# A change to a kernel

A Trainium2 kernel in Tile. Each change is traced through the code before it is run; then its result is given, and at the end why.

## The inputs

From the reference program:

~~~python
D_MODEL = 2048
BATCH = 1
SEQ = 512
DEPTH = 1
MIX_WIDTH = D_MODEL
FOURIER_HEAD_DIM = 128
FOURIER_HEADS = (MIX_WIDTH // 2) // FOURIER_HEAD_DIM
FOURIER_WIDTH = FOURIER_HEADS * FOURIER_HEAD_DIM
GMLP_HEAD_DIM = 128
GMLP_HEADS = (MIX_WIDTH - FOURIER_WIDTH) // GMLP_HEAD_DIM
GMLP_WIDTH = GMLP_HEADS * GMLP_HEAD_DIM
CHUNK = 128
IN_WIDTH = FOURIER_WIDTH + 2 * GMLP_WIDTH
D_FF = (-(-8 * D_MODEL // (3 * 256))) * 256
EPS = 1e-6
kernel_name = "hybrid_fnet_gmlp_encoder_block"
_drawn_inputs = setup_inputs
def setup_inputs(seed: int = 0) -> dict:
    key = jax.random.key(seed)
    ks = jax.random.split(key, 16)
    f32 = jnp.float32
    L = DEPTH
    x = jax.random.normal(ks[0], (BATCH, SEQ, D_MODEL), f32)
    norm_mix = 1.0 + 0.02 * jax.random.normal(ks[1], (L, D_MODEL), f32)
    w_in = jax.random.normal(ks[2], (L, D_MODEL, IN_WIDTH), f32) * D_MODEL ** -0.5
    w_fourier = jax.random.normal(ks[3], (L, FOURIER_HEADS, FOURIER_HEAD_DIM, FOURIER_HEAD_DIM), f32) * FOURIER_HEAD_DIM ** -0.5
    sgu_norm = 1.0 + 0.02 * jax.random.normal(ks[4], (L, GMLP_WIDTH), f32)
    w_spatial = jax.random.normal(ks[5], (L, GMLP_HEADS, CHUNK, CHUNK), f32) * CHUNK ** -0.5
    b_spatial = 1.0 + 0.02 * jax.random.normal(ks[6], (L, GMLP_HEADS, CHUNK), f32)
    w_out = jax.random.normal(ks[7], (L, MIX_WIDTH, D_MODEL), f32) * MIX_WIDTH ** -0.5
    norm_ffn = 1.0 + 0.02 * jax.random.normal(ks[8], (L, D_MODEL), f32)
    w_gate = jax.random.normal(ks[9], (L, D_MODEL, D_FF), f32) * D_MODEL ** -0.5
    w_up = jax.random.normal(ks[10], (L, D_MODEL, D_FF), f32) * D_MODEL ** -0.5
    w_down = jax.random.normal(ks[11], (L, D_FF, D_MODEL), f32) * D_FF ** -0.5
    norm_final = 1.0 + 0.02 * jax.random.normal(ks[12], (D_MODEL,), f32)
    return {"x": x, "norm_mix": norm_mix, "w_in": w_in, "w_fourier": w_fourier,
            "sgu_norm": sgu_norm, "w_spatial": w_spatial, "b_spatial": b_spatial,
            "w_out": w_out, "norm_ffn": norm_ffn, "w_gate": w_gate, "w_up": w_up,
            "w_down": w_down, "norm_final": norm_final}
def setup_inputs(seed=0):
    import zlib
    import numpy as np
    out = dict(_drawn_inputs(seed))
    spreads = {}
    factors = {'norm_mix': 3.354,
     'sgu_norm': 24.09,
     'b_spatial': 22.946,
     'norm_ffn': 13.978,
     'norm_final': 8.474}
    for name, (base, spread) in spreads.items():
        noise = np.random.default_rng([zlib.crc32(name.encode()), seed]).standard_normal(out[name].shape)
        drawn = base * np.exp(spread * noise) if base else spread * noise
        out[name] = __import__('jax').numpy.asarray(drawn.astype(out[name].dtype))
    for name, factor in factors.items():
        out[name] = (out[name] * factor).astype(out[name].dtype)
    return out
~~~

## The kernel

This version passes the check below.

~~~python
import math
from contextlib import ExitStack
import numpy as np
import concourse.bass as bass
import concourse.tile as tile
from concourse import mybir
from concourse._compat import with_exitstack
F32 = mybir.dt.float32
F32R = mybir.dt.float32r
BF16 = mybir.dt.bfloat16
AF = mybir.ActivationFunctionType
ALU = mybir.AluOpType
P = 128
D = 2048
S = 512
KT = D // P
NT = S // P
HEADS = 8
GW = HEADS * P
DFF = 5632
FT = DFF // P
EPS = 1e-6
U = 1024
GATE_AT = 2
WARM = 10
GELU_C = math.sqrt(2.0 / math.pi)
H = S // 2
QUADS = 10
@with_exitstack
def encoder_block(ctx, tc, a, out):
    nc = tc.nc
    mm = nc.tensor.matmul
    ctx.enter_context(tc.manual_schedule(engines={mybir.EngineType.SP}))
    const = ctx.enter_context(tc.tile_pool(name="const", bufs=1))
    wpool = ctx.enter_context(tc.tile_pool(name="w", bufs=3))
    hpool = ctx.enter_context(tc.tile_pool(name="h", bufs=2 * KT))
    spool = ctx.enter_context(tc.tile_pool(name="s", bufs=25))
    small = ctx.enter_context(tc.tile_pool(name="small", bufs=2))
    psum = ctx.enter_context(tc.tile_pool(name="ps", bufs=8, space=bass.MemoryType.PSUM))
    def bank(name):
        return psum.tile([P, S], F32, tag="ps", name=name)
    def slot(name, dtype=F32, shape=(P, U)):
        return spool.tile(list(shape), dtype, tag="s", name=name)
    def htile(name):
        return hpool.tile([P, S], F32R, tag="h", name=name)
    def weights(src, name, pieces=1):
        raw = wpool.tile([P, U], F32, tag="raw", name=f"raw_{name}")
        hi = wpool.tile([P, U], F32R, tag="hi", name=f"hi_{name}")
        lo = wpool.tile([P, U], F32R, tag="lo", name=f"lo_{name}")
        for i in range(pieces):
            c = slice(i * U // pieces, (i + 1) * U // pieces)
            nc.sync.dma_start(raw[:, c], src[:, c])
            if pieces > 1 and i == 0:
                nc.sync.dma_start(xrs[0][:, 1, :], a["xT"][0][:, 1, :])
            nc.scalar.copy(hi[:, c], raw[:, c])
            nc.vector.tensor_sub(lo[:, c], raw[:, c], hi[:, c])
        return hi, lo
    def mm3(ps, lhs, rhs, first, last):
        mm(ps, lhs[0], rhs[0], start=first, stop=False)
        mm(ps, lhs[0], rhs[1], start=False, stop=False)
        mm(ps, lhs[1], rhs[0], start=False, stop=last)
    g_mix = const.tile([P, KT], F32, name="g_mix")
    ones = const.tile([P, P], F32, name="ones")
    nc.vector.memset(ones, 1.0)
    ps = bank("warm")
    for _ in range(WARM):
        mm(ps[:, :P], ones, ones, start=True, stop=True)
    ident = const.tile([P, P], F32, name="ident")
    eps = const.tile([P, 1], F32, name="eps")
    nc.vector.memset(eps, EPS)
    g_sgu = const.tile([P, HEADS], F32, name="g_sgu")
    g_ffn = const.tile([P, KT], F32, name="g_ffn")
    def rsqrt(dst, ssq, scale, shape, name):
        n = shape[1]
        if n == S:
            w, x = slot(f"rsq_{name}", F32, (P, 2, S)), slot(f"rst_{name}", F32, (P, S))
            var, r, t = w[:, 0, :], w[:, 1, :], x
        else:
            w = small.tile([P, 3 * n], F32, tag=f"rsq{n}", name=f"rsq_{name}")
            var, r, t = w[:, :n], w[:, n : 2 * n], w[:, 2 * n :]
        nc.scalar.activation(t, ssq, AF.Sqrt, bias=eps, scale=scale)
        nc.vector.tensor_scalar(var, ssq, scale, EPS, op0=ALU.mult, op1=ALU.add)
        nc.vector.reciprocal(r, t)
        nc.vector.tensor_mul(var, var, r)
        nc.vector.tensor_add(var, var, t)
        nc.vector.reciprocal(r, var)
        nc.vector.tensor_scalar_mul(dst, r, 2.0)
    hT = []
    acc = slot("acc", F32, (P, S))
    xrs = {0: slot("xr0", F32, (P, 2, S))}
    nc.sync.dma_start(xrs[0][:, 0, :], a["xT"][0][:, 0, :])
    nc.sync.dma_start(g_mix, a["norm_mix"])
    def load_h(k):
        if k % 2 == 0 and k:
            xrs[k // 2] = slot(f"xr{k}", F32, (P, 2, S))
            nc.sync.dma_start(xrs[k // 2], a["xT"][k // 2])
        xr = xrs[k // 2][:, k % 2, :]
        hi, lo = htile(f"hhi{k}"), htile(f"hlo{k}")
        g = g_mix[:, k : k + 1]
        nc.scalar.mul(hi, xr, g)
        nc.vector.scalar_tensor_tensor(lo, xr, g, hi, op0=ALU.mult, op1=ALU.subtract)
        hT.append((hi, lo))
        if k == 0:
            nc.scalar.activation(acc, xr, AF.Square)
        else:
            sq = slot(f"sq{k}", F32, (P, S))
            nc.scalar.activation(sq, xr, AF.Square)
            nc.gpsimd.tensor_tensor(out=acc, in0=acc, in1=sq, op=ALU.add)
    def by_token(pss, units, nk, lhs, name, per_k=None, then=()):
        then = dict(then)
        for kk in range(nk // 2):
            hi, lo = weights(units[kk], f"{name}_{kk}", 2 if per_k is not None and kk == 0 else 1)
            for j in range(2):
                k = 2 * kk + j
                if per_k is not None:
                    per_k(k)
                h = lhs(k)
                c = slice(j * S, (j + 1) * S)
                for m in range(NT):
                    t = slice(m * P, (m + 1) * P)
                    mm3(pss[m], (h[0][:, t], h[1][:, t]), (hi[:, c], lo[:, c]), k == 0, k == nk - 1)
            for work in then.get(kk, ()):
                work()
    def by_feature(ps, units, nk, rhs, name):
        per = U // P
        for kk in range(nk // per):
            hi, lo = weights(units[kk], f"{name}_{kk}")
            for j in range(per):
                k = kk * per + j
                c = slice(j * P, (j + 1) * P)
                mm3(ps, (hi[:, c], lo[:, c]), rhs(k), k == 0, k == nk - 1)
    def split(src, dst):
        nc.scalar.copy(dst[0], src)
        nc.vector.tensor_sub(dst[1], src, dst[0])
    def pair(name, width=U):
        if width == U:
            return slot(name + "_hi", F32R), slot(name + "_lo", F32R)
        t = slot(name, F32R, (P, 2, S))
        return t[:, 0, :], t[:, 1, :]
    rstd = const.tile([P, NT], F32, name="rstd")
    rstdB = const.tile([P, S], F32, name="rstdB")
    yf = []
    def fourier_evacuate(pss, n, scaled):
        at = slot(f"a{n}a", F32, (P, 2, S)), slot(f"a{n}b", F32, (P, 2, S))
        av = [at[m // 2][:, m % 2, :] for m in range(NT)]
        for m in range(NT):
            if scaled:
                nc.scalar.mul(av[m], pss[m], rstd[:, m : m + 1])
            elif m % 2:
                nc.scalar.copy(av[m], pss[m])
            else:
                nc.vector.tensor_copy(av[m], pss[m])
        return av
    cls, cs, X = [None, None], [None, None], {}
    def fourier_classes(av, n, scaled):
        if not scaled:
            for m in range(NT):
                nc.vector.tensor_scalar_mul(av[m], av[m], rstd[:, m : m + 1])
        tmp = slot(f"at{n}", F32, (P, 2, S))
        e, o = tmp[:, 0, :], tmp[:, 1, :]
        c = slot(f"ac{n}a", F32, (P, 2, S)), slot(f"ac{n}b", F32, (P, 2, S))
        u, v, y0, y2 = c[0][:, 0, :], c[0][:, 1, :], c[1][:, 0, :], c[1][:, 1, :]
        nc.vector.tensor_sub(u, av[0], av[2])
        nc.vector.tensor_sub(v, av[1], av[3])
        nc.vector.tensor_add(e, av[0], av[2])
        nc.vector.tensor_add(o, av[1], av[3])
        nc.vector.tensor_add(y0, e, o)
        nc.vector.tensor_sub(y2, e, o)
        cls[n] = []
        for i, y in enumerate((u, v, y0, y2)):
            p = pair(f"cls{n}_{i}", S)
            split(y, p)
            cls[n].append(p)
    def both(x, c):
        return x[0][:, c], x[1][:, c]
    def head_columns(h):
        return slice((h % 4) * P, (h % 4 + 1) * P)
    def fourier_tokens(h):
        u, v, y0, y2 = (both(x, head_columns(h)) for x in cls[h // 4])
        ps = bank(f"dft{h}")
        b = ps.rearrange("p (b c) -> p b c", c=P)[:, 0::3, :]
        for i, (st, lo_) in enumerate(((u, 0), (v, 256))):
            mm3(b, st, both(par["tab"], slice(lo_, lo_ + 256)), i == 0, i == 1)
        b = ps.rearrange("p (b c) -> p b c", c=64)[:, 2::3, :]
        mm3(b, y2, both(par["tab"], slice(640, 768)), True, True)
        mm3(ps[:, 192:320], y0, both(par["tab"], slice(512, 640)), True, True)
        X[h] = pair(f"X{h}", S)
        split(ps, X[h])
    def fourier_features(h):
        c = head_columns(h)
        E, O = bank(f"E{h}"), bank(f"O{h}")
        mm3(E[:, :258], both(cs[h // 4][0], c), both(X[h], slice(0, 258)), True, True)
        mm3(O[:, :256], both(cs[h // 4][1], c), both(X[h], slice(256, 512)), True, True)
        w = slot(f"ey{h}", F32, (P, 2, S))
        Es, y = w[:, 0, :], w[:, 1, :]
        nc.scalar.copy(Es[:, :258], E[:, :258])
        for sign, op in ((1, ALU.add), (-1, ALU.subtract)):
            d = y[:, 1::4] if sign > 0 else y[:, 511::-4]
            nc.vector.tensor_tensor(d, Es[:, 0:128], O[:, 128:256], op=op)
            d = y[:, 2:256:4] if sign > 0 else y[:, 510:256:-4]
            nc.vector.tensor_tensor(d, Es[:, 128:192], O[:, 64:128], op=op)
            d = y[:, 4:256:4] if sign > 0 else y[:, 508:256:-4]
            nc.vector.tensor_tensor(d, Es[:, 193:256], O[:, 1:64], op=op)
        nc.vector.tensor_copy(y[:, 0::256], Es[:, 192:257:64])
        Y = pair(f"yf{h}", S)
        split(y, Y)
        yf.append(Y)
    par = {}
    def load_tables():
        par["tab"], par["wf"] = slot("tab"), slot("wf")
        nc.sync.dma_start(par["tab"], a["tables"])
        nc.sync.dma_start(par["wf"], a["w_fourier"])
    def split_tables():
        for k in ("tab", "wf"):
            raw, par[k] = par[k], pair(k + "s")
            split(raw, par[k])
    def fourier_weights(n):
        cs[n] = []
        for i in range(2):
            ps = bank(f"cs{n}_{i}")
            w = both(par["wf"], slice(n * S, (n + 1) * S))
            mm3(ps, both(par["tab"], slice(768 + i * P, 896 + i * P)), w, True, True)
            p = pair(f"csw{n}_{i}", S)
            split(ps, p)
            cs[n].append(p)
    def token_squares():
        ps = bank("ssq")
        for m in range(NT):
            mm(ps[:, m : m + 1], acc[:, m * P : (m + 1) * P], ones[:, 0:1], start=True, stop=True)
        rsqrt(rstd, ps[:, :NT], 1.0 / D, [P, NT], "mix")
    def token_squares_everywhere():
        ps = bank("ssqB")
        mm(ps, ones, acc, start=True, stop=True)
        rsqrt(rstdB, ps, 1.0 / D, [P, S], "mixB")
    def load_small():
        nc.sync.dma_start(ident, a["ident"])
        nc.sync.dma_start(g_sgu, a["sgu_norm"])
        nc.sync.dma_start(g_ffn, a["norm_ffn"])
    def load_spatial():
        par["wsp"], par["bB"] = slot("wsp"), slot("bB")
        nc.gpsimd.dma_start(par["wsp"], a["w_spatial"])
        nc.gpsimd.dma_start(par["bB"], a["b_spatial"].partition_broadcast(P))
    def split_spatial():
        raw, par["wsp"] = par["wsp"], pair("wsps")
        split(raw, par["wsp"])
    pss = [bank(f"a0_{m}") for m in range(NT)]
    by_token(pss, a["w_a"][0], KT, lambda k: hT[k], "a0", load_h, {5: [load_tables], 6: [load_small]})
    av0 = fourier_evacuate(pss, 0, False)
    pss = [bank(f"a1_{m}") for m in range(NT)]
    by_token(
        pss,
        a["w_a"][1],
        KT,
        lambda k: hT[k],
        "a1",
        then={
            1: [token_squares, split_tables],
            3: [lambda: fourier_classes(av0, 0, False)],
            5: [lambda: fourier_weights(0)],
            6: [lambda: fourier_weights(1)],
        },
    )
    av1 = fourier_evacuate(pss, 1, True)
    fourier_classes(av1, 1, True)
    def gelu2(z, s, dst):
        nc.vector.tensor_scalar(s, s, GELU_C * 0.044715, GELU_C, op0=ALU.mult, op1=ALU.add)
        nc.gpsimd.tensor_tensor(out=s, in0=s, in1=z, op=ALU.mult)
        nc.scalar.activation(s, s, AF.Tanh)
        nc.vector.scalar_tensor_tensor(dst, s, 1.0, z, op0=ALU.add, op1=ALU.mult)
    v2 = [slot(f"v2_{m}") for m in range(NT)]
    vss = const.tile([P, NT, 2], F32, name="vss")
    def tokens(h):
        return lambda: fourier_tokens(h)
    def features(h):
        return lambda: fourier_features(h)
    thens = (
        {0: [tokens(0)], **{h: [tokens(h), features(h - 1)] for h in range(1, HEADS)}},
        {0: [features(HEADS - 1)], 3: [token_squares_everywhere], 4: [load_spatial], 6: [split_spatial]},
    )
    for n in range(2):
        pss = [bank(f"v{n}_{m}") for m in range(NT)]
        by_token(pss, a["w_v"][n], KT, lambda k: hT[k], f"v{n}", then=thens[n])
        for m in range(NT):
            t = slot(f"vt{n}_{m}", F32, (P, 2, S))
            z, s = t[:, 0, :], t[:, 1, :]
            nc.scalar.mul(z, pss[m], rstd[:, m : m + 1])
            nc.scalar.activation(s, z, AF.Square)
            d = v2[m][:, n * S : (n + 1) * S]
            gelu2(z, s, d)
            nc.scalar.activation(s, d, AF.Square, accum_out=vss[:, m, n : n + 1])
    vsum = const.tile([P, NT], F32, name="vsum")
    nc.vector.tensor_add(vsum, vss[:, :, 0], vss[:, :, 1])
    vr = const.tile([P, NT], F32, name="vr")
    rsqrt(vr, vsum, 0.25 / GW, [P, NT], "sgu")
    nc.vector.tensor_scalar_mul(vr, vr, 0.5)
    vn = []
    for m in range(NT):
        hi, lo = pair(f"vn{m}")
        nc.scalar.mul(hi, v2[m], vr[:, m : m + 1])
        nc.vector.scalar_tensor_tensor(lo, v2[m], vr[:, m : m + 1], hi, op0=ALU.mult, op1=ALU.subtract)
        vn.append((hi, lo))
    sv = [t.rearrange("p (a b) -> p a b", b=S) for t in v2]
    def spatial(h):
        ps = bank(f"sv{h}")
        c = slice(h * P, (h + 1) * P)
        for n in range(NT):
            mm3(ps[:, n * P : (n + 1) * P], both(vn[n], c), both(par["wsp"], c), True, True)
        b = par["bB"][:, c].unsqueeze(1).to_broadcast([P, NT, P])
        nc.vector.scalar_tensor_tensor(
            sv[h // 2][:, h % 2, :].rearrange("p (n c) -> p n c", c=P),
            ps.rearrange("p (n c) -> p n c", c=P),
            g_sgu[:, h : h + 1],
            b,
            op0=ALU.mult,
            op1=ALU.add,
        )
    yg = []
    us = []
    def gate(h):
        z = us[h]
        nc.vector.scalar_tensor_tensor(z, z, 0.5, sv[h // 2][:, h % 2, :], op0=ALU.mult, op1=ALU.mult)
        Y = pair(f"yg{h}", S)
        split(z, Y)
        yg.append(Y)
    for h in range(HEADS):
        ps = bank(f"u{h}")
        by_feature(ps, a["w_u"][h], KT, lambda k: hT[k], f"u{h}")
        t = slot(f"ut{h}", F32, (P, 2, S))
        z, s = t[:, 0, :], t[:, 1, :]
        nc.vector.tensor_mul(z, ps, rstdB)
        nc.scalar.activation(s, z, AF.Square)
        gelu2(z, s, z)
        us.append(z)
        if h == GATE_AT:
            for i in range(HEADS):
                spatial(i)
            for i in range(h):
                gate(i)
        if h >= GATE_AT:
            gate(h)
    mix = yf + yg
    x2 = [[slot(f"x2_{m}_{i}") for i in range(2)] for m in range(NT)]
    def load_x(i):
        for m in range(NT):
            nc.sync.dma_start(x2[m][i], a["x"][m * P : (m + 1) * P, i * U : (i + 1) * U])
    def x2c(m, n):
        return x2[m][n // 2][:, (n % 2) * S : (n % 2 + 1) * S]
    xss = const.tile([P, NT, 4], F32, name="xss")
    h2 = []
    def transposes(n):
        for i in range(4):
            c = 4 * n + i
            ps = bank(f"xt{c}")
            for m in range(NT):
                nc.tensor.transpose(ps[:, m * P : (m + 1) * P], x2c(m, n)[:, i * P : (i + 1) * P], ident)
            hi, lo = htile(f"h2hi{c}"), htile(f"h2lo{c}")
            g = g_ffn[:, c : c + 1]
            nc.scalar.mul(hi, ps, g)
            nc.vector.scalar_tensor_tensor(lo, ps, g, hi, op0=ALU.mult, op1=ALU.subtract)
            h2.append((hi, lo))
    def squares(m, n, dst):
        j = small.tile([P, S], BF16, tag="sq", bufs=1, name=f"xsq{m}_{n}")
        nc.scalar.activation(j, x2c(m, n), AF.Square, accum_out=dst)
    for n in range(4):
        pss = [bank(f"o{n}_{m}") for m in range(NT)]
        by_token(pss, a["w_out"][n], KT, lambda k: mix[k], f"o{n}", then={4: [lambda: load_x(n)]} if n < 2 else {})
        for m in range(NT):
            nc.vector.tensor_add(x2c(m, n), pss[m], x2c(m, n))
            squares(m, n, xss[:, m, n : n + 1])
        transposes(n)
    xs = const.tile([P, NT], F32, name="xs")
    nc.vector.tensor_reduce(xs, xss, axis=mybir.AxisListType.X, op=ALU.add)
    rstd2 = const.tile([P, NT], F32, name="rstd2")
    rsqrt(rstd2, xs, 1.0 / D, [P, NT], "ffn")
    rg = rstdB
    def ffn_scales():
        ps = bank("rstd2B")
        for m in range(NT):
            dg = small.tile([P, P], F32, tag="dg", name=f"dg{m}")
            nc.vector.tensor_scalar_mul(dg, ident, rstd2[:, m : m + 1])
            mm(ps[:, m * P : (m + 1) * P], ones, dg, start=True, stop=True)
        nc.vector.tensor_copy(rg, ps)
    fss = const.tile([P, NT, 4], F32, name="fss")
    act = [None] * FT
    class Item:
        load = prep = run = out = late = staticmethod(lambda: None)
        def split_weights(self, raw, name):
            self.hi = wpool.tile([P, U], F32R, tag="hi", name=f"hi_{name}")
            self.lo = wpool.tile([P, U], F32R, tag="lo", name=f"lo_{name}")
            split(raw, (self.hi, self.lo))
    class RawUnit(Item):
        def __init__(self, src, name):
            self.src, self.name = src, name
        def load(self):
            self.raw = wpool.tile([P, U], F32, tag="raw", name=f"raw_{self.name}")
            nc.sync.dma_start(self.raw, self.src)
        def prep(self):
            self.split_weights(self.raw, self.name)
    pgu = {}
    acts = {}
    class GateUp(RawUnit):
        def __init__(self, f, up, kk):
            self.f, self.up, self.kk = f, up, kk
            super().__init__(a["w_up" if up else "w_gate"][f][kk], f"{'up' if up else 'g'}{f}_{kk}")
        def run(self):
            f, per = self.f, U // P
            if self.kk == 0:
                pgu[self.up] = bank(f"{'up' if self.up else 'g'}{f}")
            for j in range(per):
                k = self.kk * per + j
                c = slice(j * P, (j + 1) * P)
                mm3(pgu[self.up], (self.hi[:, c], self.lo[:, c]), h2[k], k == 0, k == KT - 1)
        def out(self):
            if self.kk == 0:
                return
            f = self.f
            if not self.up:
                if f == 0:
                    ffn_scales()
                if f % 2 == 0:
                    acts[f // 2] = slot(f"act{f // 2}", F32, (P, 2, S))
                self.z = acts[f // 2][:, f % 2, :]
                self.s = small.tile([P, S], F32, tag="act", bufs=1, name=f"s{f}")
                nc.vector.tensor_mul(self.z, pgu[0], rg)
                nc.scalar.activation(self.s, self.z, AF.Tanh, scale=0.5)
                pgu["gate"] = self
            else:
                s, z = pgu["gate"].s, pgu["gate"].z
                nc.vector.scalar_tensor_tensor(s, pgu[1], 0.5, rg, op0=ALU.mult, op1=ALU.mult)
                nc.vector.tensor_mul(z, z, s)
        def late(self):
            if self.kk and not self.up:
                nc.vector.scalar_tensor_tensor(self.z, self.s, 1.0, self.z, op0=ALU.add, op1=ALU.mult)
    ORDER = (1, 2, 5, 6, 3, 7, 4)
    usum = [slot(f"u{np_}", F32, (P, 2, S)) for np_ in range(2)]
    for np_ in range(2):
        nc.gpsimd.memset(usum[np_], 0.0)
    def out_block(k, t, np_):
        return x2c(2 * (k // 10 - 1) + t, 2 * np_ + k % 10 - 1)
    PRODUCTS = {}
    class Product(Item):
        def __init__(self, q, np_, i):
            self.q, self.np_, self.i, self.name = q, np_, i, f"{q}_{np_}_{i}"
        def load(self):
            k = {1: 11, 2: 21, 5: 12, 6: 22}.get(self.i)
            if k:
                r = PRODUCTS.setdefault((self.q, self.np_), {})
                r[k] = slot(f"w{k}_{self.q}_{self.np_}")
                nc.sync.dma_start(r[k], a["w_down"][2 * self.q + k // 10 - 1][2 * self.np_ + k % 10 - 1])
        def prep(self):
            i, r = self.i, PRODUCTS[self.q, self.np_]
            A1, A2 = acts[2 * self.q], acts[2 * self.q + 1]
            A11, A21, A12, A22 = A1[:, :, :H], A1[:, :, H:], A2[:, :, :H], A2[:, :, H:]
            if i == 5:
                r["x"] = slot(f"x{self.name}", F32, (P, 2, H))
                nc.vector.tensor_sub(r["x"], A21, A22)
            elif i == 6:
                nc.vector.tensor_sub(r["x"], r["x"], A11)
            elif i == 3:
                nc.vector.tensor_add(r["x"], r["x"], A12)
            elif i == 7:
                nc.vector.tensor_sub(r["x"], A11, A21)
            x = {1: A11, 2: A12, 4: A22}.get(i, r.get("x"))
            self.X = slot(f"X{self.name}", F32R, (P, 2, 2, H))
            if i == 5:
                nc.vector.tensor_add(r[11], r[11], r[12])
            elif i == 6:
                nc.vector.tensor_add(r[11], r[11], r[22])
            elif i == 7:
                nc.vector.tensor_add(r[12], r[12], r[22])
            elif i == 4:
                nc.vector.tensor_add(r[11], r[11], r[21])
            split(x, (self.X[:, 0], self.X[:, 1]))
            self.split_weights(r[{1: 11, 2: 21, 5: 11, 6: 11, 3: 22, 7: 12, 4: 11}[i]], f"d{self.name}")
        def run(self):
            i, r = self.i, PRODUCTS[self.q, self.np_]
            more = i in (2, 3)
            if not more:
                r["ps"] = [bank(f"d{self.name}_{t}") for t in range(2)]
                if i == 5:
                    r["ps5"] = r["ps"]
            elif i == 3:
                r["ps"] = r["ps5"]
            X = self.X
            self.ps = r["ps"]
            for j in range(2):
                c = slice(j * S, (j + 1) * S)
                hi, lo = self.hi[:, c], self.lo[:, c]
                for t in range(2):
                    l, p = slice(t * P, (t + 1) * P), self.ps[t]
                    mm(p, X[:, 0, j, l], hi, start=j == 0 and not more, stop=False, skip_group_check=True)
                    mm(p, X[:, 0, j, l], lo, start=False, stop=False, skip_group_check=True)
                    mm(p, X[:, 1, j, l], hi, start=False, stop=j == 1, skip_group_check=True)
        def out(self):
            i, np_ = self.i, self.np_
            for t in range(2):
                if i in (1, 6):
                    d = usum[np_][:, t, :]
                else:
                    d = out_block({2: 11, 5: 22, 3: 12, 7: 21, 4: 21}[i], t, np_)
                nc.vector.tensor_add(d, self.ps[t], d)
                if i == 7:
                    d = out_block(22, t, np_)
                    nc.vector.tensor_sub(d, d, self.ps[t])
    class Fold(Item):
        def __init__(self, np_):
            self.np_ = np_
        def out(self):
            for t in range(2):
                for k in (12, 21, 22):
                    d = out_block(k, t, self.np_)
                    nc.vector.tensor_tensor(d, d, usum[self.np_][:, t, :], op=ALU.add if k == 21 else ALU.subtract)
    fr = const.tile([P, NT], F32, name="fr")
    fs = const.tile([P, NT], F32, name="fs")
    rest = []
    def down(i, m, n, w):
        ps = bank(f"l{i}_{m}_{n}")
        for j in range(2):
            c = slice(j * S, (j + 1) * S)
            mm3(ps, both(rest[2 * i + j], slice(m * P, (m + 1) * P)), (w.hi[:, c], w.lo[:, c]), j == 0, j == 1)
        return ps
    class Last(RawUnit):
        def __init__(self, n):
            self.n = n
            super().__init__(a["w_down"][FT // 2 - 2][n], f"dk{n}")
        def run(self):
            self.ps = [down(0, m, self.n, self) for m in range(NT)]
        def out(self):
            tails[self.n].prep()
            for m in range(NT):
                nc.vector.tensor_add(x2c(m, self.n), self.ps[m], x2c(m, self.n))
    class Tail(RawUnit):
        def __init__(self, n):
            super().__init__(a["w_down"][FT // 2 - 1][n], f"dl{n}")
        def prep(self):
            self.hi, self.lo = pair(self.name)
            split(self.raw, (self.hi, self.lo))
            load_unit()
    class Split(Item):
        def __init__(self, i):
            self.i = i
        def out(self):
            for f in range(2):
                p = pair(f"al{self.i}_{f}", S)
                split(acts[FT // 2 - 2 + self.i][:, f, :], p)
                rest.append(p)
    items = []
    pending = []
    for q in range(FT // 4):
        for i in range(16):
            items.append(GateUp(4 * q + i // 4, i // 2 % 2, i % 2))
            if i > 0 and pending:
                items.append(pending.pop(0))
            if q == QUADS and i in (8, 14):
                items.append(Split(0) if i == 8 else Fold(0))
        pending = [Product(q, np_, i) for np_ in range(2) for i in ORDER]
    items += [Fold(1), Split(1)]
    items += [Last(n) for n in range(4)]
    tails = [Tail(n) for n in range(4)]
    units = [x for x in items if isinstance(x, RawUnit)]
    units[-1:] = [tails[0], units[-1], *tails[1:]]
    def load_unit():
        if units:
            units.pop(0).load()
    def drive(items, lead=8):
        for _ in range(3):
            load_unit()
        works = [x for x in items if not isinstance(x, (Split, Fold))]
        loaded = set()
        for x in works[:2]:
            yield x
            load_unit()
        behind = []
        k = 0
        for x in items:
            if x in works:
                if k + 2 < len(works):
                    y = works[k + 2]
                    y.prep()
                    if isinstance(y, RawUnit):
                        load_unit()
                for y in works[k : k + lead]:
                    if isinstance(y, Product) and y not in loaded:
                        y.load()
                        loaded.add(y)
                k += 1
            for y in behind:
                y.late()
            x.run()
            x.out()
            behind = [x]
    ENG = mybir.EngineType
    with tc.manual_schedule(engines={ENG.SP, ENG.PE, ENG.DVE, ENG.Activation, ENG.Pool}):
        for x in drive(items):
            x.prep()
    gB = [slot(f"gB{i}") for i in range(2)]
    for i in range(2):
        nc.sync.dma_start(gB[i], a["norm_final"][:, i * U : (i + 1) * U].partition_broadcast(P))
    for m in range(NT):
        o = [slot(f"o{m}_{i}") for i in range(2)]
        oc = [o[n // 2][:, (n % 2) * S : (n % 2 + 1) * S] for n in range(4)]
        for n in range(4):
            nc.vector.tensor_add(x2c(m, n), down(1, m, n, tails[n]), x2c(m, n))
            squares(m, n, fss[:, m, n : n + 1])
            final = m == NT - 1 and n == 3
            (nc.vector if final else nc.gpsimd).tensor_tensor(
                out=oc[n], in0=x2c(m, n), in1=gB[n // 2][:, (n % 2) * S : (n % 2 + 1) * S], op=ALU.mult
            )
        r = fr[:, m : m + 1]
        nc.vector.tensor_reduce(fs[:, m : m + 1], fss[:, m, :], axis=mybir.AxisListType.X, op=ALU.add)
        rsqrt(r, fs[:, m : m + 1], 1.0 / D, [P, 1], f"fin{m}")
        for n in range(4):
            if n % 2:
                nc.scalar.mul(oc[n], oc[n], r)
            else:
                nc.vector.tensor_scalar_mul(oc[n], oc[n], r)
            nc.sync.dma_start(out[m * P : (m + 1) * P, n * S : (n + 1) * S], oc[n])
def tables():
    p = np.arange(P)[:, None]
    def cs(k):
        x = 2.0 * np.pi * ((p * np.asarray(k)[None, :]) % S) / S
        return np.cos(x), np.sin(x)
    c1, s1 = cs(4 * np.arange(128) + 1)
    c2, s2 = cs(4 * np.arange(64) + 2)
    c0, _ = cs(4 * np.arange(65))
    _, s0 = cs(4 * np.arange(1, 64))
    x = 2.0 * np.pi * ((p * np.arange(P)[None, :]) % P) / P
    cols = [c1, -s1, -s1, -c1, c0, -s0, c2, -s2, np.cos(x) / 256.0, np.sin(x) / 256.0]
    return np.ascontiguousarray(np.concatenate(cols, axis=1).astype(np.float32))
def lay_out(inputs):
    i = {k: np.asarray(v) for k, v in inputs.items()}
    per = U // P
    def rows(w):
        k, n = w.shape
        w = w.reshape(k // 256, 2, P, n // S, S)
        return w.transpose(3, 0, 2, 1, 4).reshape(n // S, k // 256, P, U)
    def cols(w):
        k, n = w.shape
        w = w.reshape(k // U, per, P, n // P, P)
        return w.transpose(3, 0, 2, 1, 4).reshape(n // P, k // U, P, U)
    w_in = i["w_in"][0]
    a = {
        "x": i["x"][0],
        "xT": i["x"][0].T.reshape(KT // 2, 2, P, S).transpose(0, 2, 1, 3),
        "norm_mix": i["norm_mix"][0].reshape(KT, P).T,
        "w_a": rows(w_in[:, :GW]),
        "w_u": cols(w_in[:, GW : 2 * GW]),
        "w_v": rows(w_in[:, 2 * GW :]),
        "w_fourier": i["w_fourier"][0].transpose(1, 0, 2).reshape(P, GW),
        "sgu_norm": i["sgu_norm"][0].reshape(HEADS, P).T,
        "w_spatial": i["w_spatial"][0].transpose(2, 0, 1).reshape(P, GW),
        "b_spatial": i["b_spatial"].reshape(1, GW),
        "w_out": rows(i["w_out"][0]),
        "norm_ffn": i["norm_ffn"][0].reshape(KT, P).T,
        "w_gate": cols(i["w_gate"][0]),
        "w_up": cols(i["w_up"][0]),
        "w_down": rows(i["w_down"][0]).transpose(1, 0, 2, 3),
        "norm_final": i["norm_final"].reshape(1, D),
        "tables": tables(),
        "ident": np.eye(P, dtype=np.float32),
    }
    return {k: np.ascontiguousarray(v) for k, v in a.items()}
def kernel(**inputs):
    import concourse.bacc as bacc
    from concourse.bass_utils import run_bass_kernel_spmd
    nc = bacc.Bacc("TRN2", target_bir_lowering=False, num_devices=1)
    arrays = {f"in_{k}": v for k, v in lay_out(inputs).items()}
    aps = {
        k[3:]: nc.dram_tensor(k, v.shape, mybir.dt.from_np(v.dtype), kind="ExternalInput").ap()
        for k, v in arrays.items()
    }
    out = nc.dram_tensor("out_dram", (S, D), F32, kind="ExternalOutput").ap()
    with tile.TileContext(nc) as tc:
        encoder_block(tc, aps, out)
    r = run_bass_kernel_spmd(nc, [arrays], core_ids=[0])
    return r.results[0]["out_dram"].reshape(1, S, D)
~~~

## The check

Each version is built for the chip and then run in the instruction-level simulator with its race detector on. The run must end, and the outputs must be finite and agree with the reference within bounds. A version can fail by a data race, a semaphore race, a deadlock, NaN or inf, wrong values, a read of memory that it has not written, or a refusal by the build. The simulator fills memory that was never written with NaN and refuses most reads of bytes that still belong to an earlier tile. Tile gives a tile its slot at its first write; tiles of one tag take their slots in the order in which the code first writes them, while other ready work may be reordered; a deadlock over slots is found when the kernel is built.

## Change 1, to the kernel above

~~~diff
--- before.py
+++ after.py
@@ -26,6 +26,7 @@
 GELU_C = math.sqrt(2.0 / math.pi)
 H = S // 2
 QUADS = 10
+FIRST, BLOCKS = 4, 20
 @with_exitstack
 def encoder_block(ctx, tc, a, out):
     nc = tc.nc
@@ -34,7 +35,8 @@
     const = ctx.enter_context(tc.tile_pool(name="const", bufs=1))
     wpool = ctx.enter_context(tc.tile_pool(name="w", bufs=3))
     hpool = ctx.enter_context(tc.tile_pool(name="h", bufs=2 * KT))
-    spool = ctx.enter_context(tc.tile_pool(name="s", bufs=25))
+    spool = ctx.enter_context(tc.tile_pool(name="s", bufs=26))
+    dram = ctx.enter_context(tc.tile_pool(name="dram", bufs=1, space=bass.MemoryType.DRAM))
     small = ctx.enter_context(tc.tile_pool(name="small", bufs=2))
     psum = ctx.enter_context(tc.tile_pool(name="ps", bufs=8, space=bass.MemoryType.PSUM))
     def bank(name):
@@ -345,6 +347,7 @@
             nc.sync.dma_start(x2[m][i], a["x"][m * P : (m + 1) * P, i * U : (i + 1) * U])
     def x2c(m, n):
         return x2[m][n // 2][:, (n % 2) * S : (n % 2 + 1) * S]
+    xd = dram.tile([NT, 2, P, U], F32, name="xd")
     xss = const.tile([P, NT, 4], F32, name="xss")
     h2 = []
     def transposes(n):
@@ -358,9 +361,9 @@
             nc.scalar.mul(hi, ps, g)
             nc.vector.scalar_tensor_tensor(lo, ps, g, hi, op0=ALU.mult, op1=ALU.subtract)
             h2.append((hi, lo))
-    def squares(m, n, dst):
+    def squares(m, n, dst, of=None):
         j = small.tile([P, S], BF16, tag="sq", bufs=1, name=f"xsq{m}_{n}")
-        nc.scalar.activation(j, x2c(m, n), AF.Square, accum_out=dst)
+        nc.scalar.activation(j, (of or x2c)(m, n), AF.Square, accum_out=dst)
     for n in range(4):
         pss = [bank(f"o{n}_{m}") for m in range(NT)]
         by_token(pss, a["w_out"][n], KT, lambda k: mix[k], f"o{n}", then={4: [lambda: load_x(n)]} if n < 2 else {})
@@ -368,6 +371,9 @@
             nc.vector.tensor_add(x2c(m, n), pss[m], x2c(m, n))
             squares(m, n, xss[:, m, n : n + 1])
         transposes(n)
+        if n % 2:
+            for m in range(NT):
+                nc.gpsimd.dma_start(xd[m, n // 2], x2[m][n // 2])
     xs = const.tile([P, NT], F32, name="xs")
     nc.vector.tensor_reduce(xs, xss, axis=mybir.AxisListType.X, op=ALU.add)
     rstd2 = const.tile([P, NT], F32, name="rstd2")
@@ -381,7 +387,8 @@
             mm(ps[:, m * P : (m + 1) * P], ones, dg, start=True, stop=True)
         nc.vector.tensor_copy(rg, ps)
     fss = const.tile([P, NT, 4], F32, name="fss")
-    act = [None] * FT
+    ad = dram.tile([FT // 2, P, 2, S], F32, name="ad")
+    cs_ = {}
     class Item:
         load = prep = run = out = late = staticmethod(lambda: None)
         def split_weights(self, raw, name):
@@ -398,6 +405,9 @@
             self.split_weights(self.raw, self.name)
     pgu = {}
     acts = {}
+    def keep(p):
+        if p < FT // 2 - 2:
+            nc.gpsimd.dma_start(ad[p], acts.pop(p))
     class GateUp(RawUnit):
         def __init__(self, f, up, kk):
             self.f, self.up, self.kk = f, up, kk
@@ -428,20 +438,131 @@
                 s, z = pgu["gate"].s, pgu["gate"].z
                 nc.vector.scalar_tensor_tensor(s, pgu[1], 0.5, rg, op0=ALU.mult, op1=ALU.mult)
                 nc.vector.tensor_mul(z, z, s)
+                if f % 2:
+                    keep(f // 2)
         def late(self):
             if self.kk and not self.up:
                 nc.vector.scalar_tensor_tensor(self.z, self.s, 1.0, self.z, op0=ALU.add, op1=ALU.mult)
     ORDER = (1, 2, 5, 6, 3, 7, 4)
-    usum = [slot(f"u{np_}", F32, (P, 2, S)) for np_ in range(2)]
-    for np_ in range(2):
-        nc.gpsimd.memset(usum[np_], 0.0)
+    usum = [None, None]
     def out_block(k, t, np_):
-        return x2c(2 * (k // 10 - 1) + t, 2 * np_ + k % 10 - 1)
+        return cs_[k, np_][:, t, :]
+    def xc(m, n):
+        return cs_[10 * (m // 2 + 1) + n % 2 + 1, n // 2][:, m % 2, :]
+    forms = {}
+    class Forms(Item):
+        def __init__(self, j):
+            self.j = j
+        def out(self):
+            j = self.j
+            raw = slot(f"hr{j}", F32, (P, 2, S))
+            x = slot(f"hx{j}", F32, (P, 4, H))
+            for i, h in enumerate((h2[j], h2[KT // 2 + j])):
+                nc.vector.tensor_add(raw[:, i, :], h[0], h[1])
+            A11, A21, A12, A22 = raw[:, 0, :H], raw[:, 0, H:], raw[:, 1, :H], raw[:, 1, H:]
+            nc.vector.tensor_sub(x[:, 0, :], A21, A22)
+            nc.vector.tensor_sub(x[:, 1, :], x[:, 0, :], A11)
+            nc.vector.tensor_add(x[:, 2, :], x[:, 1, :], A12)
+            nc.vector.tensor_sub(x[:, 3, :], A11, A21)
+            for i, (fa, fb) in enumerate(((5, 6), (3, 7))):
+                t = slot(f"hf{j}_{i}", F32R, (P, 2, 2, H))
+                split(x[:, 2 * i : 2 * i + 2, :], (t[:, 0], t[:, 1]))
+                forms[fa, j], forms[fb, j] = ((t[:, 0, k, :], t[:, 1, k, :]) for k in range(2))
+            for i, (k, c) in {1: (j, 0), 2: (KT // 2 + j, 0), 4: (KT // 2 + j, H)}.items():
+                forms[i, j] = both(h2[k], slice(c, c + H))
+    GORDER = (1, 6, 2, 7, 5, 4, 3)
+    class Matrix:
+        def __init__(self, p, up):
+            self.p, self.up, self.name = p, up, f"{'up' if up else 'g'}b{p}"
+            w = a["w_up" if up else "w_gate"]
+            self.src = {11: w[2 * p][0], 12: w[2 * p + 1][0], 21: w[2 * p][1], 22: w[2 * p + 1][1]}
+            self.r = {}
+    class Block(Item):
+        def __init__(self, m, i):
+            self.m, self.i = m, i
+        def load(self):
+            m = self.m
+            for k in {1: (11, 12, 22), 6: (21,)}.get(self.i, ()):
+                m.r[k] = slot(f"w{k}_{m.name}")
+                nc.sync.dma_start(m.r[k], m.src[k])
+        def prep(self):
+            i, r = self.i, self.m.r
+            add, sub = nc.vector.tensor_add, nc.vector.tensor_sub
+            if i == 6:
+                add(r[12], r[12], r[22])
+                add(r[11], r[11], r[12])
+            elif i == 7:
+                add(r[21], r[21], r[11])
+            elif i == 5:
+                sub(r[11], r[11], r[22])
+            self.split_weights(r[{1: 11, 6: 11, 2: 21, 7: 12, 5: 11, 4: 21, 3: 22}[i]], f"{self.m.name}_{i}")
+        def run(self):
+            m, i = self.m, self.i
+            if i == 1:
+                m.o = slot(f"o_{m.name}", F32, (P, 2, S)) if m.up else wpool.tile([P, 2, S], F32, tag="raw", name=f"o_{m.name}")
+                m.t = small.tile([P, 3, H], F32, tag="t", bufs=1, name=f"t_{m.name}")
+            more = i in (2, 3)
+            m.r["ps", i] = m.r["ps", {2: 1, 3: 5}[i]] if more else bank(f"{m.name}_{i}")
+            ps = m.r["ps", i][:, :H]
+            for j in range(KT // 2):
+                c = slice(j * P, (j + 1) * P)
+                mm3b(ps, (self.hi[:, c], self.lo[:, c]), forms[i, j], j == 0 and not more, j == KT // 2 - 1)
+        def out(self):
+            m, i = self.m, self.i
+            ps, o = m.r["ps", i][:, :H], m.o
+            m1, u, w = (m.t[:, k, :] for k in range(3))
+            if i == 1:
+                nc.scalar.copy(m1, ps)
+            elif i == 6:
+                nc.vector.tensor_add(u, ps, m1)
+            elif i == 2:
+                nc.scalar.copy(o[:, 0, :H], ps)
+            elif i == 7:
+                nc.vector.tensor_add(w, ps, u)
+            elif i == 5:
+                nc.vector.tensor_sub(o[:, 1, H:], ps, w)
+            elif i == 4:
+                nc.vector.tensor_add(o[:, 0, H:], ps, w)
+            else:
+                nc.vector.tensor_sub(o[:, 1, :H], ps, u)
+                scale = rg.unsqueeze(1).to_broadcast([P, 2, S])
+                if not m.up:
+                    pgu["o"] = o
+                    pgu["t"] = slot(f"th{m.p}", F32, (P, 2, S))
+                    nc.vector.tensor_mul(o, o, scale)
+                    nc.scalar.activation(pgu["t"], o, AF.Tanh, scale=0.5)
+                else:
+                    nc.vector.scalar_tensor_tensor(o, o, 0.5, scale, op0=ALU.mult, op1=ALU.mult)
+                    nc.vector.tensor_mul(pgu["o"], pgu["o"], o)
+                    acts[m.p] = pgu["o"]
+                    keep(m.p)
+        def late(self):
+            if self.i == 3 and not self.m.up:
+                o = pgu["o"]
+                nc.vector.scalar_tensor_tensor(o, pgu["t"], 1.0, o, op0=ALU.add, op1=ALU.mult)
+    def mm3b(ps, lhs, rhs, first, last):
+        mm(ps, lhs[0], rhs[0], start=first, stop=False, skip_group_check=True)
+        mm(ps, lhs[0], rhs[1], start=False, stop=False, skip_group_check=True)
+        mm(ps, lhs[1], rhs[0], start=False, stop=last, skip_group_check=True)
+    class Outputs(Item):
+        def out(self):
+            for np_ in range(2):
+                usum[np_] = slot(f"u{np_}", F32, (P, 2, S))
+                nc.gpsimd.memset(usum[np_], 0.0)
+                for k in (11, 22, 12, 21):
+                    t = cs_[k, np_] = slot(f"x{k}_{np_}", F32, (P, 2, S))
+                    n = 2 * np_ + k % 10 - 1
+                    for i in range(2):
+                        nc.sync.dma_start(t[:, i, :], xd[2 * (k // 10 - 1) + i, np_, :, (n % 2) * S : (n % 2 + 1) * S])
     PRODUCTS = {}
     class Product(Item):
         def __init__(self, q, np_, i):
             self.q, self.np_, self.i, self.name = q, np_, i, f"{q}_{np_}_{i}"
         def load(self):
+            if self.i == 1 and self.np_ == 0:
+                for p in (2 * self.q, 2 * self.q + 1):
+                    acts[p] = slot(f"ac{p}", F32, (P, 2, S))
+                    nc.sync.dma_start(acts[p], ad[p])
             k = {1: 11, 2: 21, 5: 12, 6: 22}.get(self.i)
             if k:
                 r = PRODUCTS.setdefault((self.q, self.np_), {})
@@ -528,7 +649,7 @@
         def out(self):
             tails[self.n].prep()
             for m in range(NT):
-                nc.vector.tensor_add(x2c(m, self.n), self.ps[m], x2c(m, self.n))
+                nc.vector.tensor_add(xc(m, self.n), self.ps[m], xc(m, self.n))
     class Tail(RawUnit):
         def __init__(self, n):
             super().__init__(a["w_down"][FT // 2 - 1][n], f"dl{n}")
@@ -545,31 +666,60 @@
                 split(acts[FT // 2 - 2 + self.i][:, f, :], p)
                 rest.append(p)
     items = []
-    pending = []
-    for q in range(FT // 4):
-        for i in range(16):
-            items.append(GateUp(4 * q + i // 4, i // 2 % 2, i % 2))
-            if i > 0 and pending:
-                items.append(pending.pop(0))
-            if q == QUADS and i in (8, 14):
-                items.append(Split(0) if i == 8 else Fold(0))
-        pending = [Product(q, np_, i) for np_ in range(2) for i in ORDER]
-    items += [Fold(1), Split(1)]
+    units = [(f, up, kk) for f in range(FT) for up in range(2) for kk in range(2)]
+    for n, x in enumerate(units[: 4 * FIRST]):
+        items.append(GateUp(*x))
+        if n % 2 and n // 2 < KT // 2:
+            items.append(Forms(n // 2))
+    for p in range(FIRST // 2, (FIRST + BLOCKS) // 2):
+        for up in range(2):
+            m = Matrix(p, up)
+            items += [Block(m, i) for i in GORDER]
+    units = units[4 * (FIRST + BLOCKS) :]
+    products = [Product(q, np_, i) for q in range(QUADS) for np_ in range(2) for i in ORDER]
+    done = 0
+    LAG = 3
+    for n, x in enumerate(units):
+        items.append(GateUp(*x))
+        if n == 0:
+            items.append(Outputs())
+        if n == len(units) - 8:
+            items.append(Split(0))
+        want = min(len(products), len(products) * max(0, n + 1 - LAG) // (len(units) - LAG - 1))
+        items += products[done:want]
+        done = want
+    items += [Fold(0), Fold(1), Split(1)]
     items += [Last(n) for n in range(4)]
     tails = [Tail(n) for n in range(4)]
-    units = [x for x in items if isinstance(x, RawUnit)]
-    units[-1:] = [tails[0], units[-1], *tails[1:]]
+    works = [x for x in items if not isinstance(x, (Split, Fold, Forms, Outputs))]
+    todo = [x for x in works if isinstance(x, RawUnit)]
+    todo[-1:] = [tails[0], todo[-1], *tails[1:]]
+    ahead = [0]
+    loaded = set()
     def load_unit():
-        if units:
-            units.pop(0).load()
-    def drive(items, lead=8):
-        for _ in range(3):
-            load_unit()
-        works = [x for x in items if not isinstance(x, (Split, Fold))]
-        loaded = set()
+        ahead[0] -= 1
+    def load_ahead(k, lead=6):
+        for y in works[k : k + lead]:
+            if isinstance(y, RawUnit):
+                while todo and ahead[0] < 3 and y not in loaded:
+                    x = todo.pop(0)
+                    x.load()
+                    loaded.add(x)
+                    ahead[0] += 1
+            elif y not in loaded:
+                y.load()
+                loaded.add(y)
+        if k + lead > len(works):
+            while todo and ahead[0] < 3:
+                todo.pop(0).load()
+                ahead[0] += 1
+    def drive():
+        load_ahead(0)
         for x in works[:2]:
-            yield x
-            load_unit()
+            x.prep()
+            if isinstance(x, RawUnit):
+                load_unit()
+        load_ahead(2)
         behind = []
         k = 0
         for x in items:
@@ -579,10 +729,7 @@
                     y.prep()
                     if isinstance(y, RawUnit):
                         load_unit()
-                for y in works[k : k + lead]:
-                    if isinstance(y, Product) and y not in loaded:
-                        y.load()
-                        loaded.add(y)
+                load_ahead(k + 3)
                 k += 1
             for y in behind:
                 y.late()
@@ -591,8 +738,7 @@
             behind = [x]
     ENG = mybir.EngineType
     with tc.manual_schedule(engines={ENG.SP, ENG.PE, ENG.DVE, ENG.Activation, ENG.Pool}):
-        for x in drive(items):
-            x.prep()
+        drive()
     gB = [slot(f"gB{i}") for i in range(2)]
     for i in range(2):
         nc.sync.dma_start(gB[i], a["norm_final"][:, i * U : (i + 1) * U].partition_broadcast(P))
@@ -600,11 +746,11 @@
         o = [slot(f"o{m}_{i}") for i in range(2)]
         oc = [o[n // 2][:, (n % 2) * S : (n % 2 + 1) * S] for n in range(4)]
         for n in range(4):
-            nc.vector.tensor_add(x2c(m, n), down(1, m, n, tails[n]), x2c(m, n))
-            squares(m, n, fss[:, m, n : n + 1])
+            nc.vector.tensor_add(xc(m, n), down(1, m, n, tails[n]), xc(m, n))
+            squares(m, n, fss[:, m, n : n + 1], xc)
             final = m == NT - 1 and n == 3
             (nc.vector if final else nc.gpsimd).tensor_tensor(
-                out=oc[n], in0=x2c(m, n), in1=gB[n // 2][:, (n % 2) * S : (n % 2 + 1) * S], op=ALU.mult
+                out=oc[n], in0=xc(m, n), in1=gB[n // 2][:, (n % 2) * S : (n % 2 + 1) * S], op=ALU.mult
             )
         r = fr[:, m : m + 1]
         nc.vector.tensor_reduce(fs[:, m : m + 1], fss[:, m, :], axis=mybir.AxisListType.X, op=ALU.add)
@@ -663,7 +809,7 @@
 def kernel(**inputs):
     import concourse.bacc as bacc
     from concourse.bass_utils import run_bass_kernel_spmd
-    nc = bacc.Bacc("TRN2", target_bir_lowering=False, num_devices=1)
+    nc = bacc.Bacc("TRN2", target_bir_lowering=False, num_devices=1, dynamic_dma_scratch_size=8192)
     arrays = {f"in_{k}": v for k, v in lay_out(inputs).items()}
     aps = {
         k[3:]: nc.dram_tensor(k, v.shape, mybir.dt.from_np(v.dtype), kind="ExternalInput").ap()
~~~

### Trace

1. Hunks in order.
   - New `FIRST, BLOCKS = 4, 20`.
   - `spool` goes from 25 to 26 slots; a DRAM pool is added, holding `xd` and `ad`.
   - `squares` takes `of`.
   - After w_out n=1 and n=3, Pool DMAs store `x2` to `xd`.
   - `keep` stores act pairs to `ad` and pops them.
   - `out_block` and `xc` address `cs_`.
   - `Forms` builds Winograd combinations of `h2`. `Matrix`/`Block` compute gate/up for f 4..23 through seven half-width products, with small tag "t" and tag "raw" reused for `o`.
   - `Outputs` reloads the residual from `xd` and zeroes `usum`.
   - `Product.load` reloads acts.
   - The item list, loader and `drive` are rewritten.
   - The tail uses `xc`; the DMA scratch becomes 8192.

2. Space per partition, in bytes.
   - w: 9×4096 = 36864. h: 32×2048 = 65536. s: 26×4096 = 106496. Sum 208896.
   - const: ones 512, ident 512, rstdB 2048, and fourteen small tiles at 32-byte padding, about 576. Sum 3648.
   - small: sq 1024, dg 2×512, act 2048, new t 3×256×4 = 3072, rsq4 2×64, rsq1 2×32. Sum 7360.
   - Total 219904. The Trainium skill gives 224 KiB active per partition less the descriptor scratch; with 8192 that leaves about 221,000, about 1,100 spare. The old total, 212736 against about 212,800, fits the same accounting. Space suffices if the scratch argument counts bytes per partition, as its name and size suggest.

3. Is the algebra right? Let A11, A21 be the token halves of k tile j, and A12, A22 those of tile 8+j. `cols` makes `w[f][0]` k tiles 0..7, so `src` 11, 12, 21, 22 is (k half, f).
   - Forms: 5 = A21−A22, 6 = that −A11, 3 = that +A12, 7 = A11−A21; 1, 2, 4 = A11, A12, A22.
   - Weights in order 1,6,2,7,5,4,3: W11; `add(r[12], r[12], r[22])` then r11 = W11+W12+W22; W21; r12 = W12+W22, while r21 becomes the sum of all four; r11−W22 = W11+W12; r21; W22.
   - u = M1+M6 and w = u+M7 = A21W11 − A22(W11+W12+W22).
   - M1+M2 = C11. M5−w = A21W12+A22W22 = C22. w+M4 = A21W11+A22W21 = C21. M5+M3−u = A11W12+A12W22 = C12.
   - The stores `o[:, 0, :H]`, `o[:, 1, H:]`, `o[:, 0, H:]`, `o[:, 1, :H]` match.

4. PSUM. Block 2 continues block 1's bank with start False, after `nc.scalar.copy(m1, ps)`; block 3 continues block 5's bank after the C22 read. Each accumulation has a bank to itself, and the skill's PSUM page makes a start clear only its own bank, so groups between do no harm. Five banks per matrix fit in eight. Each DVE instruction takes one PSUM input; tile dependencies order the ACT/DVE reads against the next matmul.

5. Does the scaling survive? The gate: `o*rg`, tanh of half, then `late` does o(1+tanh) before the next item runs. The up: 0.5·rg·up, multiplied in, then `keep`. The result is SiLU(gate)·up. `rg` is filled by `ffn_scales` at f=0, long before the first block. Only `keep` consumes `acts[m.p]`.

6. Loader. At iteration k, `works[k + 2]` is prepped, then `load_ahead(k + 3)` covers up to k+8. A needed raw unit is first in the preceding window; if it is not loaded, no unit before it is unprepped, so `ahead` is 0 and it loads. Block 21 is loaded with block 6, one item before block 2 preps it. Around the tail: once Last(2) is prepped, tail0, Last(3) and tail1 hold the three slots; `tails[0].prep()` and Last(3)'s prep free room for tail2 and tail3. Three raw slots suffice.

7. Can gate `o` in tag "raw" block? One is live at a time. Around index B, the first GateUp after the blocks, three loads are requested near k=B−6, the third waiting until one of the three `raw` tiles held then, the first two loads and `o_gb11`, is released. Every weight of the last up matrix was already queued earlier on SP, so these releases do not depend on a later SP load.

8. Slots in tag "s". Forms keep 16. In blocks: four weights of the current matrix, four of the next, plus `th` or up's `o`, one at a time: 25. At the end of Forms: 14+2 hf, hr, hx, 7 weights, act1: 26. Before B: 16 + 4 weights + o + ac 2 + w11, w21, w12 = 26. Does this hang? No: each release is reached by instructions already queued.

9. Later phase: `Outputs` 10, act 1, products. 80 units, 140 products, at most two products between units, so six works hold at most four. Weights peak at 6 (four current, next two), ac 4 at a q change, x 1, X 3: 25, with one pending store 26. Split(0) adds two at n=72, when the q 8→9 change is over (P125 already prepped): again at most 25. Ending: 8 residual, 4 rest, 8 tail, 2 gB leave four for `o`.

10. Are acts stored before reload? q=9 needs p=19, f=39, stored at n=63; its load is issued at n=69. q=8: stored by n=47, product about n=64. For q=0..5 all come from earlier phases. acts[20] finishes at n=71; Split(0) follows n=72. Both are p≥20 and not popped.

11. Residual addressing: `cs_[k, np_]` row i reads xd[2(k//10−1)+i, np_] at column half n%2; `xc` inverts exactly that. Every `xd` slice is stored after n=1 or n=3. The first product, Product 0, comes after n=3, while `Outputs` follows n=0. DRAM order rests on tile dependencies, with DMA semaphores; the skill says issue on a queue alone would not order the store and reload.

12. Operands: F32R reads with F32 outputs occur in `Forms`; `split` takes [P,2,H] on both sides; DMAs touch only SBUF and DRAM, and none cast. Pool never touches PSUM. Final count: n=79 gives min(140, 141), so all products are issued.

13. Weighing: algebra, order and addressing close. Riskiest is the slot count of 26, closed by the window of six works, and the SBUF margin of about 1,100 bytes, which rests on `dynamic_dma_scratch_size=8192`. Extra rounding from Winograd sums is small against three-term float32 products. The forecast is a pass.

Verdict before the run: it passes the check (chance of passing: 77 in 100).

### Result

The version passed the check. It also gave the right result on a Trainium2 chip.

## Why change 1 passed

A near version deadlocked:

~~~text
DeadlockException: Deadlock detected!
Tile t_upb9_7675 (needed by I-7701, InstTensorCopy from kernel.py::515) is waiting for a slot of tag 'raw' of pool 'w' (bufs=3); all of that tag's slots are held by o_gb9_7452, raw_g20_0_7637, raw_g20_1_7671.
If the tiles on a line above must be live at the same time, raise bufs= for their tag or give some of them another tag.
  line 819, in kernel: with tile.TileContext(nc) as tc:
~~~

From that version to this one:

~~~diff
--- before.py
+++ after.py
@@ -27,5 +27,5 @@
 H = S // 2
 QUADS = 10
-FIRST, BLOCKS = 4, 16
+FIRST, BLOCKS = 4, 20
 @with_exitstack
 def encoder_block(ctx, tc, a, out):
@@ -36,5 +36,5 @@
     wpool = ctx.enter_context(tc.tile_pool(name="w", bufs=3))
     hpool = ctx.enter_context(tc.tile_pool(name="h", bufs=2 * KT))
-    spool = ctx.enter_context(tc.tile_pool(name="s", bufs=27))
+    spool = ctx.enter_context(tc.tile_pool(name="s", bufs=26))
     dram = ctx.enter_context(tc.tile_pool(name="dram", bufs=1, space=bass.MemoryType.DRAM))
     small = ctx.enter_context(tc.tile_pool(name="small", bufs=2))
@@ -362,7 +362,7 @@
             nc.vector.scalar_tensor_tensor(lo, ps, g, hi, op0=ALU.mult, op1=ALU.subtract)
             h2.append((hi, lo))
-    def squares(m, n, dst):
+    def squares(m, n, dst, of=None):
         j = small.tile([P, S], BF16, tag="sq", bufs=1, name=f"xsq{m}_{n}")
-        nc.scalar.activation(j, x2c(m, n), AF.Square, accum_out=dst)
+        nc.scalar.activation(j, (of or x2c)(m, n), AF.Square, accum_out=dst)
     for n in range(4):
         pss = [bank(f"o{n}_{m}") for m in range(NT)]
@@ -501,5 +501,5 @@
             if i == 1:
                 m.o = slot(f"o_{m.name}", F32, (P, 2, S)) if m.up else wpool.tile([P, 2, S], F32, tag="raw", name=f"o_{m.name}")
-                m.t = wpool.tile([P, 3, H], F32, tag="raw", name=f"t_{m.name}")
+                m.t = small.tile([P, 3, H], F32, tag="t", bufs=1, name=f"t_{m.name}")
             more = i in (2, 3)
             m.r["ps", i] = m.r["ps", {2: 1, 3: 5}[i]] if more else bank(f"{m.name}_{i}")
@@ -748,5 +748,5 @@
         for n in range(4):
             nc.vector.tensor_add(xc(m, n), down(1, m, n, tails[n]), xc(m, n))
-            squares(m, n, fss[:, m, n : n + 1])
+            squares(m, n, fss[:, m, n : n + 1], xc)
             final = m == NT - 1 and n == 3
             (nc.vector if final else nc.gpsimd).tensor_tensor(
~~~

The tightest place is tag `raw`, with three slots, around the last up matrix. Let B be the works index of the first `GateUp` after the blocks. `load_ahead(k + 3)` takes in work B at k=B−8 and B+1 at k=B−7, both before up block 1 (index B−7) runs. With the gate's `o`, all three slots are then held. In the near version `m.t` was also a `raw` tile, and its first write, `nc.scalar.copy(m1, ps)` (line 515, counted on from the hunk at line 501), came next. That matches the message: `t_upb9` waits while `o_gb9`, `raw_g20_0` and `raw_g20_1` hold the tag.

None could be freed. The two raw units are split in `prep` at k=B−2 and k=B−1, and `o_gb9` is stored by `keep` after up block 3. All of that follows the copy in the manual order.

This version takes `m.t` from `small` with `tag="t", bufs=1`, so no up-block write needs a `raw` slot (its `o` is a `slot`). The third load, at k=B−6, waits for one of the three `raw` tiles to be released; the up matrix's weights were queued on SP before it. The deciding rule, that tiles of one tag share its `bufs` slots and wait for a release, comes from the code and the message.

The trace in hindsight. The forecast was right. Step 7 decided it: gate `o` plus two early loads fill `raw`, and the third load can wait safely. It did not say that this holds only because `m.t` has its own tag; step 2 merely counted those 3072 bytes. Step 6 is false in "one item before block 2 preps it": with gate or up block 1 at index s, block 6 enters the window and loads 21 at k=s−7, while block 2 preps at k=s, seven iterations later; the conclusion stands. The sums 219904 and about 1,100 spare, 80 units, 140 products, n=63 and n=71 recount correctly. The pass settles the doubts over the scratch size and the 26 slots. Step 8's "already queued" was asserted without listing the releases. Its sum of 26 before B is only an upper bound: the up matrix's last raw weight is split at k=B−3, before w21 (k=B−2) and w12 (k=B−1) are loaded.

To carry over. When a long-lived result or scratch tile shares a tag with prefetched loads, list what the prefetch holds at the tile's first write, and check that some holder is released by work placed before that write in the manual order.
